# A change to a kernel

A Trainium2 kernel in raw Bass. Each change is traced through the code before it is run; then its result is given, and at the end why.

## The inputs

From the reference program:

~~~python
D_MODEL = 2048
BATCH = 1
SEQ = 256
DEPTH = 2
MIX_WIDTH = D_MODEL
N_MIXERS = 4
GROUP_WIDTH = MIX_WIDTH // N_MIXERS
FN_HEADS = 4
FN_HEAD_DIM = GROUP_WIDTH // FN_HEADS
S5_GROUP_CH = 16
S5_GROUPS = GROUP_WIDTH // S5_GROUP_CH
S5_STATE = 64
HEAD_DIM = 128
ATT_HEADS = GROUP_WIDTH // HEAD_DIM
KV_HEADS = ATT_HEADS // 2
Q_BLOCK = 128
GRID_W = 64
ROPE_THETA = 10000.0
AXIS_ROT_DIM = HEAD_DIM // 2
RW_HEAD_DIM = 64
RW_HEADS = GROUP_WIDTH // RW_HEAD_DIM
RW_DECAY_LORA = 32
RW_AICL_LORA = 32
RW_GATE_LORA = 96
RW_GN_EPS = 64e-5
PEER_HEADS = 8
PEER_KEY_DIM = 128
PEER_HALF = PEER_KEY_DIM // 2
PEER_N_KEYS = 128
PEER_EXPERTS = PEER_N_KEYS * PEER_N_KEYS
PEER_TOPK = 16
PEER_CHUNK = 128
NORM_EPS = 1e-6
COL_SIZES = (GROUP_WIDTH, GROUP_WIDTH, ATT_HEADS * HEAD_DIM, KV_HEADS * HEAD_DIM,
             KV_HEADS * HEAD_DIM, GROUP_WIDTH, GROUP_WIDTH, GROUP_WIDTH, GROUP_WIDTH)
PROJ_WIDTH = sum(COL_SIZES)
kernel_name = 'hymba_style_hybrid_encoder_peer'
~~~

The reference program's inputs, by name, type and shape:

~~~text
x: float32 [1, 256, 2048]
norm_mix: float32 [2, 2048]
w_in: float32 [2, 2048, 4096]
fourier_w: float32 [2, 512, 512]
s5_lam_re: float32 [2, 2, 32, 64]
s5_lam_im: float32 [2, 2, 32, 64]
s5_log_step: float32 [2, 2, 32]
s5_b_re: float32 [2, 2, 32, 64, 16]
s5_b_im: float32 [2, 2, 32, 64, 16]
s5_c_re: float32 [2, 2, 32, 16, 64]
s5_c_im: float32 [2, 2, 32, 16, 64]
s5_d: float32 [2, 32, 16]
s5_w_glu: float32 [2, 512, 512]
attn_q_norm: float32 [2, 128]
attn_k_norm: float32 [2, 128]
rwkv_mu: float32 [2, 4, 2, 512]
rwkv_w0: float32 [2, 2, 512]
rwkv_w1: float32 [2, 2, 512, 32]
rwkv_w2: float32 [2, 2, 32, 512]
rwkv_a0: float32 [2, 2, 512]
rwkv_a1: float32 [2, 2, 512, 32]
rwkv_a2: float32 [2, 2, 32, 512]
rwkv_g1: float32 [2, 512, 96]
rwkv_g2: float32 [2, 96, 512]
rwkv_k_k: float32 [2, 512]
rwkv_k_a: float32 [2, 512]
rwkv_r_k: float32 [2, 8, 64]
rwkv_ln_w: float32 [2, 512]
rwkv_ln_b: float32 [2, 512]
branch_norm: float32 [2, 2048]
w_out: float32 [2, 2048, 2048]
norm_ffn: float32 [2, 2048]
peer_w_query: float32 [2, 2048, 1024]
peer_sub_keys: float32 [2, 8, 2, 128, 64]
peer_u: float32 [2, 16384, 2048]
peer_v: float32 [2, 16384, 2048]
~~~

## The kernel

This version passes the check below. Parts that the changes do not touch are left out, as marked.

~~~python
import math
from contextlib import ExitStack
import numpy as np
import concourse.bass as bass
from concourse import mybir
P = 128
F32 = mybir.dt.float32
U32 = mybir.dt.uint32
ALU = mybir.AluOpType
ACT = mybir.ActivationFunctionType
AX = mybir.AxisListType
DEPTH, SEQ, D = 2, 256, 2048
TB = SEQ // P
KT = D // P
# ... lines 15 to 18 left out
NORM_EPS = 1e-6
HEAD = 128
SCALE = HEAD ** -0.5
S5P, S5C, S5G = 64, 16, 32
CH = 32
NCH = SEQ // CH
CPB = P // CH
RH = 64
PEER_H, KEYS, TOPK = 8, 128, 16
EXPERTS = KEYS * KEYS
HALF_K = 8
WRING = 3
TILES = KEYS
SLOTS = 3
RING = 4
SET, SETS, STEPS = 32, 3, 32
DENSE = SEQ - SET * SETS
ROWS_IN = SETS * 2 * STEPS
GROUP = 4
GROUPS = DENSE // GROUP
# ... lines 39 to 45 stand in the diff
T_A, T_B, T_Q, T_K, T_V, T_R, T_RK, T_RV, T_RZ = 0, 4, 8, 12, 14, 16, 20, 24, 28
ROWS = {}
for _name, _n in (("norm_mix", 16), ("norm_ffn", 16), ("mu", 32), ("w0", 8), ("a0", 8), ("k_k", 4), ("k_a", 4),
                  ("r_k", 4), ("ln_w", 4), ("ln_b", 4), ("branch", 16), ("s5_d", 4), ("q_norm", 1), ("k_norm", 1)):
    ROWS[_name] = (sum(n for _, n in ROWS.values()), _n)
NROWS = sum(n for _, n in ROWS.values())
assert NROWS <= P
MIX_TABLES = ("rot", "cos", "sin", "dft_ch", "dft_seq")
def constants(mixing):
    p = np.arange(P)[:, None]
    q = np.arange(P)[None, :]
    parts = {"ident": p == q, "ones": np.ones((P, P)), "heads": p // RH == q // RH}
    half = HEAD // 2
    parts["rot"] = np.where(p == q + half, -1.0, 0.0) + np.where(p == q - half, 1.0, 0.0)
    t = np.arange(SEQ)
    inv = 10000.0 ** (-np.arange(0, half, 2, dtype=np.float32) / half)
    ang = np.concatenate([(t // 64)[:, None] * inv, (t % 64)[:, None] * inv], axis=-1).astype(np.float32)
    parts["cos"] = np.tile(np.cos(ang).T, (2, 1))
    parts["sin"] = np.tile(np.sin(ang).T, (2, 1))
    ch = 2 * np.pi * p * q / P
    s = 1 / math.sqrt(SEQ * P)
    parts["dft_ch"] = np.concatenate([np.cos(ch), np.sin(ch)], 1) * s
    sq = np.concatenate([2 * np.pi * (p + b * P) * t[None, :] / SEQ for b in range(TB)], 1).reshape(P, TB, SEQ)
    parts["dft_seq"] = np.concatenate([np.cos(sq), -np.sin(sq)], 2).reshape(P, TB * 2 * SEQ)
    s16, s32 = p // 16 == q // 16, p // CH == q // CH
    parts["m16U"], parts["m16L"] = s16 & (q > p), s16 & (q < p)
    parts["mXU"], parts["mXL"] = s32 & ~s16 & (q > p), s32 & ~s16 & (q < p)
    parts["m32U"], parts["m32L"] = s32 & (q > p), s32 & (q < p)
    parts["m32Ui"], parts["m32Li"] = s32 & (q >= p), s32 & (q <= p)
    parts["ident64"] = (p % RH) == np.arange(RH)[None, :]
    parts["iota"] = np.tile(np.arange(KEYS)[None, :], (P, 1))
# ... lines 77 to 82 stand in the diff
    parts = {k: v for k, v in parts.items() if (k in MIX_TABLES) == mixing}
    where, at = {}, 0
    for k, v in parts.items():
        where[k] = (at, at + v.shape[1])
        at += v.shape[1]
    return np.concatenate([np.asarray(v, np.float64) for v in parts.values()], 1).astype(np.float32), where
class Steps:
    def __init__(self, engine, own):
        self.engine, self.own, self.count = engine, own, {}
    def __call__(self, instruction, sem=None, wait=True):
        sem = self.own if sem is None else sem
        instruction.then_inc(sem, 1)
        self.count[sem.name] = self.count.get(sem.name, 0) + 1
        if wait:
            self.engine.wait_ge(sem, self.count[sem.name])
def build(nc, t, out):
    _, where = constants(False)
    whole = ExitStack()
    with whole:
        first_sem = []
        def sem(name):
            s = whole.enter_context(nc.semaphore(name))
            first_sem.append(s)
            return s
        def sb(stack, name, shape, dt=F32):
            return stack.enter_context(nc.sbuf_tensor(name, shape, dt))
# ... lines 109 to 111 left out
        consts = sb(whole, "consts", [P, where["eps_gn"][1]])
        pcol = sb(whole, "pcol", [P, NROWS])
        mus = sb(whole, "mus", [P, 16])
        layer_base = sb(whole, "layer_base", [P, 1])
        def c(name, a=None, b=None):
            lo, hi = where[name]
            return consts[:, lo if a is None else lo + a:hi if b is None else lo + b]
        def col(name, i=0, n=1):
            at = ROWS[name][0] + i
            return pcol[:, at:at + n]
        loaded, base_set, stored = sem("loaded"), sem("base_set"), sem("stored")
        with nc.Block() as block:
            @block.sync
            def _(sp):
                sp.dma_start(consts[:], t["consts"]).then_inc(loaded, 16)
                sp.dma_start(x[:], t["x"][0].rearrange("(b p) d -> p b d", p=P)).then_inc(loaded, 16)
                sp.wait_ge(loaded, 32)
            @block.vector
            def _(dve):
                dve.memset(layer_base[:], 0.0).then_inc(base_set, 1)
                dve.wait_ge(base_set, 1)
        row_in = [sem(f"row_in{i}") for i in range(RING)]
        kept = len(first_sem)
        with nc.Fori(0, DEPTH) as layer:
            rw = ExitStack()
            ycT = sb(rw, "ycT", [P, 16, SEQ])
            low = nc.sbuf_base
            rwT = sb(rw, "rwT", [P, 16, SEQ])
            mix = ExitStack()
            mixT = sb(mix, "mixT", [P, 16, SEQ])
            mixers(nc, t, layer, sem, sb, ps, c, col, x, pcol, mus, mixT, rwT, ycT)
            mix.close()
            arena = sb(rw, "arena", [P, 9 * 1024])
            bank = ps(rw, "bank", [P, 8, 512])
            out_w = {"place": arena[:, 0:8192].rearrange("p (i k n) -> p i k n", i=2, k=HALF_K),
                     "in": [sem(f"out_w_in{i}") for i in range(2)], "used": sem("out_w_used")}
            rwkv(nc, t, layer, sem, sb, bank, c, col, mus, rwT, ycT, arena, out_w)
            KB = 1024
            W = nc.alloc_sbuf_tensor_at("ex_W", [P, TILES, DENSE], F32, offset=low)
            sb(rw, "under_W", [P, (low + 80 * KB - nc.sbuf_base) // 4])
            at = lambda name, shape, kb: nc.alloc_sbuf_tensor_at(name, shape, F32, offset=low + kb * KB)
            query = {"w": at("query_w", [P, WRING, KT, P], 56), "skT": at("skT", [P, PEER_H, KEYS], 4),
                     "sk": at("rt_sk", [P, PEER_H, 2, KEYS // 2], 0), "squares": at("rt_squares", [P, GW], 8),
                     "rms": sb(rw, "rms", [P, 3, TB]), "w_in": [sem(f"query_in{i}") for i in range(WRING)]}
            hT = [ycT[:, 4 * g:4 * g + 4] for g in range(4)]
            route(nc, t, layer, sem, sb, bank, c, col, x, ycT, hT, query, out_w)
            experts(nc, t, layer, sem, sb, bank, c, x, hT, query, W, low, layer_base, row_in)
            rw.close()
            with nc.Block() as block:
                @block.sync
                def _(sp):
                    for s in first_sem[kept:]:
                        sp.sem_clear(s)
        with nc.Block() as block:
            @block.sync
            def _(sp):
                sp.dma_start(out[0].rearrange("(b p) d -> p b d", p=P), x[:]).then_inc(stored, 16)
                sp.wait_ge(stored, 16)
PW = 256
PIECES = [T_B // 2, T_B // 2 + 1] + list(range(T_B // 2)) + list(range(T_B // 2 + 2, T_R // 2)) \
    + [T_RZ // 2, T_RZ // 2 + 1] + list(range(T_R // 2, T_RZ // 2))
PARTS = 4
PARTS_BEFORE = 12
PARTS_BATCH = 5
EL = 16
def mixers(nc, t, layer, sem, sb, ps, c, col, x, pcol, mus, mixT, rwT, ycT):
    rows_in, piece_in = sem("pj_rows_in"), [sem(f"pj_piece_in{i}") for i in range(2)]
    rows_T, cols_ready, tables_in = sem("pj_rows_T"), sem("pj_cols_ready"), sem("mix_tables_in")
    h_ready, hT_mm, hT_ready = sem("pj_h_ready"), sem("pj_hT_mm"), sem("pj_hT_ready")
# ... lines 181 to 190 left out
    with ExitStack() as st:
# ... lines 192 to 201 left out
        hT = sb(st, "pj_hT", [P, KT, SEQ])
# ... lines 203 to 213 left out
        bank = ps(st, "pj_bank", [P, 8, 512])
# ... lines 215 to 238 left out
        with nc.Block() as block:
            def rows_load(engine, which):
                for name, src in which:
                    a, n = ROWS[name]
                    r = src[layer]
# ... lines 244 to 247 left out
            def _(sp):
                rows_load(sp, ROW_SRC)
                for i, name in enumerate(("s5_lam_re", "s5_lam_im")):
                    sp.dma_start(srow[32 * i:32 * i + 32, :],
                                 t[name][layer].rearrange("d (g e) p -> (d g) (e p)", e=2)).then_inc(rows_in, 16)
                sp.dma_start(ls2[64:96, :], t["s5_log_step"][layer].rearrange("d (g e) -> (d g) e", e=2))\
                    .then_inc(rows_in, 16)
                for n, u in enumerate(PIECES):
                    if n == 2:
                        for i, name in enumerate(("s5_b_re", "s5_b_im")):
                            sp.dma_start(raw[:, i].rearrange("p (q h) -> p q h", q=32),
                                         t[name][layer].rearrange("d (g e) p h -> (e p) (d g) h", e=2)).then_inc(raw_in, 16)
                        for i, name in enumerate(("s5_c_re", "s5_c_im")):
                            sp.dma_start(raw[:, 2 + i].rearrange("p (q n) -> p q n", q=8),
                                         t[name][layer].rearrange("d (q g) h p -> (g h) (d q) p", q=GT)).then_inc(raw_in, 16)
                        sp.wait_ge(hT_mm, 8)
                        sp.dma_start(wglu, t["s5_w_glu"][layer].rearrange("(k p) n -> p k n", p=P)).then_inc(wglu_in, 16)
                    if n >= 2:
                        sp.wait_ge(piece_mm, n - 1)
                    sp.dma_start(piece[:, n % 2], t["w_in"][layer][:, u * PW:(u + 1) * PW]
# ... lines 268 to 270 left out
                    if n == left + 1:
                        sp.wait_ge(bu_mm, 16)
                        sp.dma_start(wf, t["fourier_w"][layer].rearrange("(k p) n -> p k n", p=P)).then_inc(w_four_in, 16)
            @block.tensor
            def _(pe):
# ... lines 276 to 290 left out
                def parts(first, count):
                    for part in range(first, min(first + count, PARTS * len(PIECES))):
# ... lines 293 to 298 left out
                        for k in range(8 * kh, 8 * kh + 8):
                            mm = mmul(pj_bank[:, n % 2, m * SEQ:m * SEQ + SEQ], piece[:, n % 2, k, m * P:m * P + P],
                                      hT[:, k, :], start=(m == 0 and k == 0), stop=(k == KT - 1), skip_group_check=True)
                        if r == PARTS - 1:
                            mm.then_inc(piece_mm, 1)
                parts(0, 4)
                pe.wait_ge(raw_in, 64)
                pe.wait_ge(exp_ready, 8)
                for u in range(8):
# ... lines 308 to 316 left out
                    parts(4 + u, 1)
# ... lines 318 to 344 left out
                for i in range(len(order)):
                    for half in range(2):
                        parts(PARTS_BEFORE + PARTS_BATCH * i + PARTS_BATCH // 2 * half, PARTS_BATCH // 2 + half)
# ... lines 348 to 369 left out
                parts(PARTS * left, PARTS)
# ... lines 371 to 408 left out
                parts(PARTS * left + PARTS, PARTS)
# ... lines 410 to 435 left out
                parts(PARTS * left + 2 * PARTS, PARTS)
# ... lines 437 to 528 left out
            def _(dve):
# ... lines 530 to 544 left out
                for b in range(TB):
                    for q in range(4):
                        dve.wait_ge(hT_mm, 4 * b + q + 1)
                        do(V.tensor_tensor(hT[:, 4 * q:4 * q + 4, b * P:b * P + P],
# ... lines 549 to 636 left out
                for i, (ct, d) in enumerate(order):
                    q0 = d * 16 + ct * 4
                    e = slice(None, None, -1) if d else slice(None)
                    dve.wait_ge(table_ready, i + 1)
                    for half in range(2):
                        js = slice(2 * half, 2 * half + 2)
# ... lines 643 to 683 left out
                do(V.tensor_reduce(st8[:, 0], S.rearrange("p h b n -> p (h b) n"), AX.X, ALU.max))
# ... lines 685 to 694 left out
    V, src = nc.vector, rwT[:, 4 * kind + i, :]
# ... lines 696 to 702 left out
def out_piece(nc, t, layer, out_w, engine, i):
    n, kh = OUT_PIECES[i]
    engine.dma_start(out_w["place"][:, i % 2], t["w_out"][layer][kh * HALF_K * P:(kh + 1) * HALF_K * P, n * GW:(n + 1) * GW]
# ... lines 706 to 716 left out
def rwkv(nc, t, layer, sem, sb, bank, c, col, mus, rwT, ycT, arena, out_w):
# ... lines 718 to 733 left out
    with ExitStack() as st:
# ... lines 735 to 738 left out
        low = sb(st, "rw_low", [P, SEQ])
# ... lines 740 to 756 left out
        mats = {n: arena[:, 1024 * i:1024 * i + 1024].rearrange("p (d j k) -> p d j k", d=2, j=4)
                for i, n in enumerate(("NT", "NTo", "Rb", "Aak", "Rk", "N", "N2T", "N2", "W"))}
# ... lines 759 to 775 left out
        with nc.Block() as block:
            @block.sync
            def _(sp):
                for d in range(2):
                    sp.dma_start(w1[:, :, 32 * d:32 * d + 32], t["rwkv_w1"][layer, d].rearrange("(k p) n -> p k n", p=P))\
                        .then_inc(w_in, 16)
                    sp.dma_start(w1[:, :, 64 + 32 * d:96 + 32 * d],
                                 t["rwkv_a1"][layer, d].rearrange("(k p) n -> p k n", p=P)).then_inc(w_in, 16)
                sp.dma_start(g1[:], t["rwkv_g1"][layer].rearrange("(k p) n -> p k n", p=P)).then_inc(w_in, 16)
                for d in range(2):
                    sp.dma_start(w2[32 * d:32 * d + 32, :], t["rwkv_w2"][layer, d]).then_inc(up_in, 16)
                    sp.dma_start(w2[64 + 32 * d:96 + 32 * d, :], t["rwkv_a2"][layer, d]).then_inc(up_in, 16)
                sp.dma_start(g2[:], t["rwkv_g2"][layer]).then_inc(up_in, 16)
                sp.wait_ge(pe_ev, at(PE_EV, GT - 1, "gh1"))
                for i in range(EARLY + 2):
                    if i >= 2:
                        sp.wait_ge(out_w["used"], i - 1)
                    out_piece(nc, t, layer, out_w, sp, i)
            @block.tensor
            def _(pe):
# ... lines 796 to 807 left out
                for i in range(GT):
# ... lines 809 to 818 left out
                    for u in range(4):
                        mmul(bank[:, u, 0:SEQ], w2[32 * u:32 * u + 32, i * P:i * P + P], low[32 * u:32 * u + 32, :],
# ... lines 821 to 825 left out
                for i in range(GT):
# ... lines 827 to 838 left out
                    def pairs(d, left, banks):
                        for b in range(TB):
                            for e in range(2):
                                r = slice(RH * e, RH * e + RH)
# ... lines 843 to 856 left out
                    for d in range(2):
                        dve(("pa1", "pc0")[d])
                        for b in range(TB):
                            for e in range(2):
                                r = slice(RH * e, RH * e + RH)
# ... lines 862 to 889 left out
                    for d in range(2):
                        ev(product(d, 4 + d, mats["N2"], mats["W"]))
# ... lines 892 to 894 left out
                    for d in range(2):
                        act(f"sq4{d}")
                        dve(f"w2{d}")
                        ev(product(d, d, mats["N4"], mats["W"]))
                    for d in range(2):
                        ev(product(d, 2 + d, mats["N4T"], mats["N4"]))
                    for d in range(2):
                        act(f"sq8{d}")
                        dve(f"w4{d}")
                        ev(product(d, 4 + d, mats["N8"], mats["W"]))
                    for d in range(2):
                        dve(f"w8{d}")
                        ev(product(d, d, mats["W"], R))
# ... lines 908 to 910 left out
                    for d in range(2):
                        act(f"no{d}")
                        ev(product(d, 4 + d, mats["W"], Yo))
                    if not last:
                        head_sums(i + 1, 1)
                    for d in range(2):
                        dve(f"z{d}")
                        for b in range(TB):
                            for e in range(2):
                                j, rows = 2 * e + b, slice(RH * e, RH * e + RH)
# ... lines 921 to 928 left out
                    for d in range(2):
# ... lines 930 to 932 left out
                        for b in range(TB):
                            for e in range(2):
                                rows = slice(RH * e, RH * e + RH)
                                for step in ("G", "H: U", "H: V"):
                                    for q in range(CPB):
                                        j, k = 2 * e + b, slice(CH * q, CH * q + CH)
# ... lines 939 to 951 left out
                for n in range(NCH):
                    pe.wait_ge(state_ready, n + 1)
                    if n < NCH - 1:
                        for q in range(Q):
                            for e in range(2):
                                r = slice(RH * e, RH * e + RH)
# ... lines 958 to 960 left out
                    for q in range(Q):
# ... lines 962 to 964 left out
                        for e in range(2):
                            r = slice(RH * e, RH * e + RH)
# ... lines 967 to 989 left out
            def _(act):
# ... lines 991 to 993 left out
                do(A.activation(low[0:64, :], bank[0:64, 0, 0:SEQ], ACT.Tanh), low_out)
                do(A.copy(low[64:128, :], bank[64:128, 0, 0:SEQ]), low_out)
# ... lines 996 to 1060 left out
            def _(dve):
# ... lines 1062 to 1089 left out
                def prepare_2(i):
# ... lines 1091 to 1099 left out
                    for d in range(2):
                        o = slice(None, None, -1) if d else slice(None)
# ... lines 1102 to 1133 left out
                for i in range(GT):
# ... lines 1135 to 1142 left out
                    for name, d, b0 in (("pa", 0, 0), ("pa", 1, 2), ("pc", 0, 4), ("pc", 1, 0)):
                        w = "UL"[d]
                        pe(f"{name}{d}")
                        if name == "pa":
# ... lines 1147 to 1149 left out
                            do(V.tensor_tensor(mats["W"][:, d], mats["NT"][:, d],
# ... lines 1151 to 1161 left out
                    def grow(name):
                        for d in range(2):
                            pe(f"{name}{d}")
                            do(V.tensor_tensor(jk(mats["W"], d), bank[:, (0 if name == "w4" else 4) + d, :],
                                               jk(mats["W"], d), ALU.add), dve_ev, wait=False)
# ... lines 1167 to 1226 left out
def query_piece(nc, t, layer, query, engine, h):
    engine.dma_start(query["w"][:, h % WRING], t["peer_w_query"][layer][:, h * P:(h + 1) * P]
                     .rearrange("(k p) n -> p k n", p=P)).then_inc(query["w_in"][h % WRING], 16)
def query_products(nc, query, bank, hT, h, first, last):
    for k in range(first, last):
        mm = nc.tensor.matmul(bank[:, h % 2, 0:SEQ], query["w"][:, h % WRING, k, :], hT[k // 4][:, k % 4, :], start=(k == 0),
                              stop=(k == KT - 1), skip_group_check=True)
    return mm
def route(nc, t, layer, sem, sb, bank, c, col, x, ycT, hT, query, out_w):
# ... lines 1236 to 1239 left out
    with ExitStack() as st:
        sk, skT, rms, squares = query["sk"], query["skT"], query["rms"], query["squares"]
        ssq = sb(st, "rt_ssq", [P, 2, 4])
        with nc.Block() as block:
            @block.sync
            def _(sp):
                sp.dma_start(sk[:], t["peer_sub_keys"][layer].rearrange("h e k d -> k h e d")).then_inc(small_in, 16)
                for i in range(EARLY + 2, len(OUT_PIECES)):
                    sp.wait_ge(out_w["used"], i - 1)
                    out_piece(nc, t, layer, out_w, sp, i)
                for h in range(WRING):
                    query_piece(nc, t, layer, query, sp, h)
            @block.tensor
            def _(pe):
# ... lines 1254 to 1275 left out
                pe.wait_ge(query["w_in"][0], 16)
                pe.wait_ge(hT_ready, 2)
                query_products(nc, query, bank, hT, 0, 0, 8)
                turn(3)
                pe.wait_ge(hT_ready, 3)
                query_products(nc, query, bank, hT, 0, 8, 12)
# ... lines 1282 to 1297 left out
            def _(dve):
                do = Steps(dve, dve_own)
                V = nc.vector
                def turned(g):
                    dve.wait_ge(turn_mm, g + 1)
                    a = 6 if g == 3 else out_bank(g)
                    do(V.tensor_tensor(hT[g].rearrange("p k (b s) -> p b k s", b=TB),
                                       bank[:, a:a + 2, :].rearrange("p b (k s) -> p b k s", k=4),
                                       col("norm_ffn", 4 * g, 4).unsqueeze(1).unsqueeze(3).to_broadcast([P, TB, 4, P]),
                                       ALU.mult), hT_ready)
                for g in range(4):
                    if g == 3:
                        turned(0)
                        turned(1)
                    dve.wait_ge(out_w["used"], 5 + g)
                    for b in range(TB):
                        xs = x[:, b, g * GW:(g + 1) * GW]
                        do(V.tensor_tensor(xs, bank[:, out_bank(g) + b, :], xs, ALU.add), x_added)
                turned(2)
                turned(3)
                dve.wait_ge(sums_ready, 8)
# ... lines 1319 to 1324 stand in the diff
    q_mm, q_out, score_mm, score_out = [sem("ex_" + n) for n in ("q_mm", "q_out", "score_mm", "score_out")]
    rms_wide, rms_mm, h_scaled = sem("ex_rms_wide"), sem("ex_rms_mm"), sem("ex_h_scaled")
    tile_in, tile_mm, tile_out = [sem(f"ex_tile_in{i}") for i in range(SLOTS)], sem("ex_tile_mm"), sem("ex_tile_out")
    best_ready, exp_ready, picks_ready, picks_mm, picks_out = [sem("ex_" + n) for n in ("best", "exp", "picks", "picks_mm",
                                                                                     "picks_out")]
    hot_ready, gates_mm, gates_put, gates_times, tile_times = [sem("ex_" + n) for n in ("hot", "gates_mm", "gates_put",
# ... lines 1331 to 1336 stand in the diff
        at = lambda name, shape, kb, dt=F32: nc.alloc_sbuf_tensor_at(name, shape, dt, offset=int(low + kb * 1024))
        qT, wide = at("ex_qT", [P, 2, SEQ], 10), at("ex_rms_w", [P, TB, P], 12)
        score = at("score", [P, TB * PEER_H, 2, KEYS], 40)
        ring = sb(st, "ex_tile", [P, SLOTS, KT * P])
        place = sb(st, "ex_row", [P, RING, D])
        h_wide = sb(st, "ex_h_wide", [P, D])
        four = sb(st, "ex_four", [P, 4, P])
        scratch = nc.sbuf_base
        sums = sb(st, "ex_sums", [P, D])
        hot1 = sb(st, "ex_hot1", [P, 2, GROUP, KEYS])
        before_hot = nc.sbuf_base
        hot2 = sb(st, "ex_hot2", [P, 2, GROUP, KEYS])
        act_w = sb(st, "ex_gelu", [P, 2, DENSE])
# ... lines 1350 to 1355 stand in the diff
        over = lambda name, shape, kb, dt=F32: nc.alloc_sbuf_tensor_at(name, shape, dt, offset=int(scratch + kb * 1024))
        left, cand = over("ex_left", [P, 256], 0), over("ex_cand", [P, TOPK, TOPK], 1)
        hot = over("ex_match", [P, 2, TOPK, TOPK], 2)
        rows_f = over("ex_rows_f", [P, PEER_H, TOPK], 4)
        top_v = over("ex_top_v", [P, 2, TOPK], 5)
        top_i = over("ex_top_i", [P, 2, TOPK], 5.125, U32)
        top_f = over("ex_top_f", [P, 2, TOPK], 5.25)
        pos = over("ex_pos", [P, TOPK], 5.375, U32)
        half_u = over("ex_half_u", [P, 2, TOPK], 5.5, U32)
        half_f = over("ex_half_f", [P, 2, TOPK], 5.625)
        total = over("ex_total", [P, TB, 2, PEER_H], 5.75)
        picks = nc.alloc_sbuf_tensor_at("ex_picks", [P, TB, 3, PEER_H, TOPK], F32, offset=before_hot)
# ... lines 1368 to 1373 stand in the diff
                def u_tile(i, slot, free):
# ... lines 1375 to 1384 stand in the diff
                    query_piece(nc, t, layer, query, sp, h)
                whole_laps = TILES // SLOTS
                for i in range(SLOTS):
                    u_tile(i, i, None)
                with sp.Fori(1, whole_laps) as lap:
                    for e in range(SLOTS):
# ... lines 1391 to 1408 stand in the diff
                    for half in range(2):
                        nc.gpsimd.indirect_dma_start(
                            out=place[:, n % RING, half * D // 2:(half + 1) * D // 2], out_offset=None,
# ... lines 1412 to 1417 stand in the diff
                def scores(h):
                    pe.wait_ge(q_out, h + 1)
                    if h:
                        pe.wait_ge(score_out, 2 * h)
                    for b in range(TB):
                        for e in range(2):
                            r = slice(64 * e, 64 * e + 64)
                            mm = mmul(bank[:, 2 + e, b * P:b * P + P], qT[r, h % 2, b * P:b * P + P],
                                      query["skT"][r, h, :], start=(b == 0), stop=True, skip_group_check=True)
                    mm.then_inc(score_mm, 1)
                for h in range(PEER_H):
                    pe.wait_ge(query["w_in"][h % WRING], 16 * (h // WRING + 1))
                    query_products(nc, query, bank, hT, h, 0 if h else 12, KT).then_inc(q_mm, 1)
                    if h == 4:
                        pe.wait_ge(rms_wide, 1)
                        for b in range(TB):
                            mm = tr(bank[:, 7, b * P:b * P + P], wide[:, b, :], c("ident"))
                        mm.then_inc(rms_mm, 1)
                    if h != 1:
                        scores(max(h - 1, 0))
                scores(PEER_H - 1)
                def tile(j):
                    pe.wait_ge(tile_in[j % SLOTS], 16 * (j // SLOTS + 1))
# ... lines 1441 to 1445 left out
                    for k in range(KT):
                        if j == 0 and k % 4 == 0:
                            pe.wait_ge(h_scaled, k // 4 + 1)
                        mm = mmul(o, ring[:, j % SLOTS, k * P:k * P + P], hT[k // 4][:, k % 4, 0:DENSE], start=(k == 0),
                                  stop=(k == KT - 1))
                    mm.then_inc(tile_mm, 1)
                def gates(g):
                    pe.wait_ge(hot_ready, g + 1)
                    if g >= len(G_BANKS):
                        pe.wait_ge(gates_times, g - len(G_BANKS) + 1)
                    for i in range(GROUP):
                        mm = mmul(bank[:, G_BANKS[g % len(G_BANKS)], i * KEYS:i * KEYS + KEYS], hot2[:, g % 2, i, :],
# ... lines 1458 to 1470 left out
                def fold(s, n):
                    pe.wait_ge(sums_ready, s + 1)
                    r = slice(SET * (s + 1), SET * (s + 2))
# ... lines 1474 to 1481 left out
                for j in range(TILES):
                    if 0 <= j - WIDEN_0 < 4:
                        widen(0, j - WIDEN_0)
                    if j == FIRST - 2:
                        pe.wait_ge(picks_ready, TB)
                        pe.wait_ge(wide_out, 3)
                        for i in range(3):
                            for b in range(TB):
                                n = min(P, DENSE - b * P)
                                mm = tr(bank[:, 6, i * DENSE + b * P:i * DENSE + b * P + n],
                                        picks[0:n, b, i].rearrange("p h k -> p (h k)"), c("ident")[0:n, 0:n])
                        mm.then_inc(picks_mm, 1)
                    if 0 <= j - FIRST < GROUPS:
                        gates(j - FIRST)
                    if 0 <= j - WIDEN_1 < 4:
                        widen(1, j - WIDEN_1)
                    if 0 <= j - FOLD_0 < 4:
                        fold(0, j - FOLD_0)
                    tile(j)
# ... lines 1501 to 1507 stand in the diff
                        widen(2, j - WIDEN_2)
                    if j - FOLD_1 in (0, 2, 4, 6):
                        fold(1, (j - FOLD_1) // 2)
                    for m in range(KT):
                        at_, lo = OUT_BANKS[m // 3], m % 3 * DENSE
                        if j == 0 and m % 3 == 0 and at_ in A_BANKS:
                            pe.wait_ge(tile_out, TILES)
                        mm = mmul(bank[:, at_, lo:lo + DENSE], ring[:, i % SLOTS, m * P:m * P + P], W[:, j, :],
                                  start=(j == 0 and m % 3 == 0), stop=(j == TILES - 1), skip_group_check=True)
                        if j == TILES - 1 and (m % 3 == 2 or m == KT - 1):
                            mm.then_inc(out_mm, 1)
                    if j < TILES - 1:
                        mm.then_inc(tile_mm, 1)
                for n in range(4):
                    fold(2, n)
                for n in range(2 * 4):
                    g, b = divmod(n, 2)
                    count = min(P, DENSE - b * P)
                    pe.wait_ge(out_out, max((4 * g + 3) // 3, n % 6 if n < 6 else 0) + 1)
# ... lines 1527 to 1533 left out
            def _(act):
                A = nc.scalar
                def scores_out(h):
                    act.wait_ge(score_mm, h + 1)
                    for b in range(TB):
                        A.activation(score[:, b * PEER_H + h], bank[:, 2:4, b * P:b * P + P], ACT.Copy,
                                     scale=query["rms"][:, 2, b:b + 1]).then_inc(score_out, 1)
# ... lines 1541 to 1546 left out
                def tile(j):
                    act.wait_ge(tile_mm, j + 1)
                    a = bank[:, A_BANKS[j % len(A_BANKS)], 0:DENSE]
                    n = min(max(j - FIRST + 1, 0) * GROUP, DENSE)
                    if n:
                        if j >= FIRST + 2:
                            act.wait_ge(tile_times, j - FIRST - 1)
                        last = A.activation(act_w[:, j % 2, 0:n], a[:, 0:n], ACT.Gelu)
                    if n < DENSE:
                        last = A.activation(W[:, j, n:DENSE], a[:, n:DENSE], ACT.Gelu)
# ... lines 1557 to 1561 left out
                def four_times(s, g):
                    a = DENSE + SET * s
                    A.copy(four[:].rearrange("p k (q s) -> p k q s", q=4),
                           hT[g][:, :, a:a + SET].unsqueeze(2).to_broadcast([P, 4, 4, SET])).then_inc(four_ready, 1)
# ... lines 1566 to 1575 left out
                for j in range(TILES):
                    if j == EXPS_1:
                        exps(1)
                    if j == FIRST - 4:
                        exps(0)
                    if j == FIRST - 2:
                        act.wait_ge(picks_mm, 1)
                        A.copy(picksT[:].rearrange("p a s -> p (a s)"), bank[:, 6, 0:3 * DENSE]).then_inc(picks_out, 1)
                    g = j - FIRST
                    if 0 <= g < GROUPS:
                        act.wait_ge(gates_mm, g + 1)
                        src = bank[:, G_BANKS[g % len(G_BANKS)], :].rearrange("p (c e) -> p e c", c=GROUP)
                        A.copy(W[:, j:TILES, GROUP * g:GROUP * g + GROUP], src[:, j:TILES, :]).then_inc(gates_put, 1)
# ... lines 1589 to 1596 left out
                    if served(j - 1) < STEPS <= served(j):
# ... lines 1598 to 1609 left out
            def _(dve):
# ... lines 1611 to 1619 left out
                def find(b, h):
# ... lines 1621 to 1633 left out
                    do(V.tensor_tensor(hot[:], half_f[:].unsqueeze(3).to_broadcast(three),
                                       c("iota", 0, TOPK).unsqueeze(1).unsqueeze(1).to_broadcast(three), ALU.is_equal))
                    do(V.tensor_tensor(hot[:], hot[:], top_f[:].unsqueeze(2).to_broadcast(three), ALU.mult))
                    do(V.tensor_reduce(picks[:, b, 0:2, h, :], hot[:], AX.X, ALU.add))
# ... lines 1638 to 1641 left out
                def share(b):
                    g = picks[:, b, 2]
                    dve.wait_ge(exp_ready, 2 - b)
                    do(V.tensor_reduce(total[:, b, 0], g, AX.X, ALU.add))
# ... lines 1646 to 1648 left out
                own = lambda s: slice(SET * (s + 1), SET * (s + 2))
                quarter = lambda q: slice(SET * q, SET * q + SET)
                def rows_of():
                    do(V.tensor_scalar(half_on[:], layer_base[:], 0.5, None, ALU.add), wait=False)
                    do(V.scalar_tensor_tensor(rows_f[:], picks[:, 1, 0], float(KEYS), picks[:, 1, 1], ALU.mult, ALU.add))
                    flat = rows_f[:].rearrange("p h k -> p (h k)")
                    for s in range(SETS):
                        for q in range(4):
                            for half, base in enumerate((layer_base, half_on)):
                                V.tensor_scalar(rows[quarter(q), s, half, :], flat[own(s), STEPS * q:STEPS * q + STEPS],
                                                base[own(s), :], 2.0, ALU.add, ALU.mult).then_inc(rows_ready, 1)
                def shares_of():
                    flat = picks[:, 1, 2].rearrange("p h k -> p (h k)")
                    for s in range(SETS):
                        for q in range(4):
                            do(V.tensor_copy(share_w[quarter(q), s, :], flat[own(s), STEPS * q:STEPS * q + STEPS]),
                               wait=(s == SETS - 1 and q == 3))
                def one_hot(g):
                    for i in range(GROUP):
                        n = GROUP * g + i
                        V.tensor_scalar(hot2[:, g % 2, i, :], c("iota"), picksT[:, 1, n:n + 1], None, ALU.is_equal)
# ... lines 1670 to 1675 stand in the diff
                    if step == 0 and table == 0:
                        dve.wait_ge(wide_out, 4 * s + 4)
                    if step == 0 and table == 1:
                        dve.wait_ge(gelu_ready, s + 1)
                        do(V.tensor_tensor(weight[:], dot_gelu[:], share_w[:, s, :], ALU.mult))
                        if s:
                            dve.wait_ge(fold_mm, 4 * s)
                    dve.wait_ge(row_in[n % RING], layer * (32 * ROWS_IN // RING) + 32 * (n // RING + 1))
                    if table == 0:
                        V.tensor_tensor_reduce(out=row, in0=row, in1=h_wide[:], scale=1.0, scalar=0.0, op0=ALU.mult,
                                               op1=ALU.add, accum_out=dot[:, step:step + 1]).then_inc(place_free, 1)
                    elif step == 0:
                        V.tensor_scalar(sums[:], row, weight[:, 0:1], None, ALU.mult).then_inc(place_free, 1)
                    else:
                        dve.wait_ge(place_free, n)
                        V.scalar_tensor_tensor(sums[:], row, weight[:, step:step + 1], sums[:], ALU.mult, ALU.add)\
                            .then_inc(place_free, 1)
                    if step == STEPS - 1:
                        dve.wait_ge(place_free, n + 1)
# ... lines 1695 to 1699 left out
                for b in range(TB):
                    do(V.tensor_copy(wide[:, b, :], query["rms"][:, 2, b:b + 1].to_broadcast([P, P])),
                       rms_wide if b else None, wait=False)
                for h in range(PEER_H):
                    find(1, h)
                    if h == 4:
                        dve.wait_ge(rms_mm, 1)
                        dve.wait_ge(q_mm, PEER_H)
                        for g in range(4):
                            do(V.tensor_tensor(hT[g], hT[g], bank[:, 7, 0:SEQ].unsqueeze(1).to_broadcast([P, 4, SEQ]),
                                               ALU.mult), h_scaled, wait=False)
                over_best(1)
                rows_of()
                for h in range(PEER_H):
                    find(0, h)
                    if h == 3:
                        share(1)
                        shares_of()
                    for n in range(2 * h, 2 * h + 2):
                        serve(n)
                over_best(0)
# ... lines 1721 to 1726 stand in the diff
                for j in range(FIRST, TILES):
                    g = j - FIRST
                    if 0 <= j - FOLD_0 < 4:
                        fold_add(0, j - FOLD_0)
                    if g < GROUPS:
                        dve.wait_ge(gates_put, g + 1)
                        dve.wait_ge(tile_out, j)
                        src = bank[:, G_BANKS[g % len(G_BANKS)], :].rearrange("p (c e) -> p e c", c=GROUP)
                        w = W[:, 0:j, GROUP * g:GROUP * g + GROUP]
                        V.tensor_tensor(w, w, src[:, 0:j, :], ALU.mult).then_inc(gates_times, 1)
                    n = min((g + 1) * GROUP, DENSE)
                    dve.wait_ge(tile_out, j + 1)
                    V.tensor_tensor(W[:, j, 0:n], W[:, j, 0:n], act_w[:, j % 2, 0:n], ALU.mult).then_inc(tile_times, 1)
                    if g + 2 < GROUPS:
# ... lines 1741 to 1746 stand in the diff
                    serve(n)
                for n in range(4):
                    fold_add(2, n)
                for n in range(2 * 4):
                    g, b = divmod(n, 2)
                    count = min(P, DENSE - b * P)
                    dve.wait_ge(back_mm, n + 1)
                    xs = x[0:count, b, g * GW:g * GW + GW]
                    V.tensor_tensor(xs, bank[0:count, OUT_BANKS[n % 6], :], xs, ALU.add).then_inc(x_added, 1)
                V.tensor_scalar(layer_base[:], layer_base[:], float(EXPERTS), None, ALU.add).then_inc(x_added, 1)
                dve.wait_ge(x_added, 2 * 4 + 1)
                dve.wait_ge(fold_added, 4 * SETS)
_INS = ["x", "norm_mix", "w_in", "fourier_w", "s5_lam_re", "s5_lam_im", "s5_log_step", "s5_b_re", "s5_b_im", "s5_c_re",
        "s5_c_im", "s5_d", "s5_w_glu", "attn_q_norm", "attn_k_norm", "rwkv_mu", "rwkv_w0", "rwkv_w1", "rwkv_w2", "rwkv_a0",
        "rwkv_a1", "rwkv_a2", "rwkv_g1", "rwkv_g2", "rwkv_k_k", "rwkv_k_a", "rwkv_r_k", "rwkv_ln_w", "rwkv_ln_b",
        "branch_norm", "w_out", "norm_ffn", "peer_w_query", "peer_sub_keys", "peer_u", "peer_v"]
def kernel(**inputs):
    import concourse.bacc as bacc
    from concourse.bass_utils import run_bass_kernel_spmd
    nc = bacc.Bacc("TRN2", target_bir_lowering=False, num_devices=1)
    arrays = {f"in_{n}": np.ascontiguousarray(inputs[n]) for n in _INS}
    u = np.asarray(inputs["peer_u"]).reshape(DEPTH, TILES, KEYS, KT, P)
# ... lines 1769 to 1775 left out
~~~

## The check

Each version is built for the chip and then run in the instruction-level simulator with its race detector on. The run must end, and the outputs must be finite and agree with the reference within bounds. A version can fail by a data race, a semaphore race, a deadlock, NaN or inf, wrong values, a read of memory that it has not written, or a refusal by the build. The simulator fills memory that was never written with NaN and refuses most reads of bytes that still belong to an earlier tile.

## Change 1, to the kernel above

~~~diff
--- before.py
+++ after.py
@@ -39,7 +39,7 @@
 FIRST = 64
 BEFORE = 30
 WIDEN_0, EXPS_1, WIDEN_1, FOLD_0 = 2, 16, 90, 114
-WIDEN_2, FOLD_1, FOLD_1_AT = 36, 80, 152
+WIDEN_2, FOLD_1, FOLD_1_AT = 28, 64, 151
 A_BANKS = (4, 5, 3)
 G_BANKS = (0, 1, 2)
 OUT_BANKS = (0, 1, 2, 3, 4, 5)
@@ -77,6 +77,7 @@
     parts["fold"] = (p % SET) == np.arange(SET)[None, :]
     parts["even"] = (p // S5C) % 2 == 0
     parts["odd"] = (p // S5C) % 2 == 1
+    parts["lane"] = p
     parts["eps"] = np.full((P, 1), NORM_EPS)
     parts["eps_kk"] = np.full((P, 1), 1e-12)
     parts["eps_gn"] = np.full((P, 1), 64e-5)
@@ -1319,6 +1320,10 @@
                 do(V.tensor_reduce(rms[:, 0], ssq[:], AX.X, ALU.add), sum_ready)
                 dve.wait_ge(rms_ready, 1)
                 do(V.reciprocal(rms[:, 2], rms[:, 1]))
+NOWHERE = 65536.0
+CHUNK = 8
+def rows_ahead(j):
+    return min(served(TILES - SLOTS - 1) + RING - 1 + j, ROWS_IN)
 def served(j):
     return BEFORE + max(j - FIRST + 1, 0) * 9 // 10
 def experts(nc, t, layer, sem, sb, bank, c, x, hT, query, W, low, layer_base, row_in):
@@ -1331,6 +1336,7 @@
                                                                                       "gates_times", "tile_times")]
     four_ready, rows_ready, place_free, dots_ready, gelu_ready, sums_ready = [sem("ex_" + n) for n in ("four", "rows", "place_free", "dots",
                                                                                           "gelu", "sums")]
+    v_in, index_ready = [sem(f"ex_v_in{i}") for i in range(SLOTS)], sem("ex_index")
     wide_mm, wide_out, fold_mm, fold_added = [sem("ex_" + n) for n in ("wide_mm", "wide_out", "fold_mm", "fold_added")]
     out_mm, out_out, back_mm, x_added, dve_own = [sem("ex_" + n) for n in ("out_mm", "out_out", "back_mm", "x_added", "dve")]
     with ExitStack() as st:
@@ -1350,6 +1356,8 @@
         picksT = sb(st, "ex_picksT", [P, 3, DENSE])
         rows = sb(st, "ex_rows", [P, SETS, 2, STEPS], U32)
         half_on = sb(st, "ex_half_on", [P, 1])
+        weighty, expert = sb(st, "ex_weighty", [P, TILES]), sb(st, "ex_expert", [P, TILES])
+        wanted = sb(st, "ex_wanted", [P, TILES], U32)
         share_w = sb(st, "ex_share", [P, SETS, STEPS])
         dot, dot_gelu = sb(st, "ex_dot", [P, STEPS]), sb(st, "ex_dot_gelu", [P, STEPS])
         weight = sb(st, "ex_weight", [P, STEPS])
@@ -1368,6 +1376,7 @@
         best = nc.alloc_sbuf_tensor_at("ex_best", [P, TB, PEER_H, TOPK], F32, offset=before_hot + 3072)
         outT = W[:, 0:KT, :]
         tables = [t[n].rearrange("l e (h d) -> (l e h) d", h=2) for n in ("peer_u", "peer_v")]
+        v_rows = t["peer_v"].rearrange("l e d -> (l e) d")
         with nc.Block() as block:
             @block.sync
             def _(sp):
@@ -1375,10 +1384,6 @@
                     if free is not None:
                         sp.wait_ge(tile_mm, free)
                     sp.dma_start(ring[:, slot, :], t["peer_uT"][layer, i].rearrange("p k e -> p (k e)"))\
-                        .then_inc(tile_in[slot], 16)
-                def v_tile(i, slot, free):
-                    sp.wait_ge(tile_mm, free)
-                    sp.dma_start(ring[:, slot, :], t["peer_v"].rearrange("l (i e) d -> l i e d", e=KEYS)[layer, i])\
                         .then_inc(tile_in[slot], 16)
                 for h in range(WRING, PEER_H):
                     sp.wait_ge(q_mm, h - WRING + 1)
@@ -1391,18 +1396,9 @@
                         u_tile(lap * SLOTS + e, e, lap * SLOTS + (e + 1 - SLOTS))
                 for i in range(whole_laps * SLOTS, TILES):
                     u_tile(i, i % SLOTS, i + 1 - SLOTS)
-                ahead = SLOTS - TILES % SLOTS
-                for i in range(ahead):
-                    v_tile(i, (TILES + i) % SLOTS, TILES + i + 1 - SLOTS)
-                with sp.Fori(0, (TILES - ahead) // SLOTS) as lap:
-                    for e in range(SLOTS):
-                        v_tile(lap * SLOTS + (ahead + e), e, lap * SLOTS + (TILES + ahead + e + 1 - SLOTS))
-                for i in range(ahead + (TILES - ahead) // SLOTS * SLOTS, TILES):
-                    v_tile(i, (TILES + i) % SLOTS, TILES + i + 1 - SLOTS)
             @block.gpsimd
             def _(pool):
-                pool.wait_ge(rows_ready, SETS * 4 * 2)
-                for n in range(ROWS_IN):
+                def gather(n):
                     s, table, step = n // (2 * STEPS), n // STEPS % 2, n % STEPS
                     if n >= RING:
                         pool.wait_ge(place_free, n - RING + 1)
@@ -1412,6 +1408,22 @@
                             in_=tables[table][:, :],
                             in_offset=bass.IndirectOffsetOnAxis(ap=rows[:, s, half, step:step + 1], axis=0))\
                             .then_inc(row_in[n % RING], 16)
+                def v_tile(j):
+                    slot = (TILES + j) % SLOTS
+                    if j % CHUNK == 0:
+                        pool.wait_ge(index_ready, j // CHUNK + 1)
+                    pool.wait_ge(tile_mm, TILES + j + 1 - SLOTS)
+                    nc.gpsimd.indirect_dma_start(
+                        out=ring[:, slot, :], out_offset=None, in_=v_rows[:, :],
+                        in_offset=bass.IndirectOffsetOnAxis(ap=wanted[:, j:j + 1], axis=0),
+                        bounds_check=DEPTH * EXPERTS - 1, oob_is_err=False).then_inc(v_in[slot], 16)
+                pool.wait_ge(rows_ready, SETS * 4 * 2)
+                for n in range(rows_ahead(0)):
+                    gather(n)
+                for j in range(TILES):
+                    v_tile(j)
+                    for n in range(rows_ahead(j), rows_ahead(j + 1)):
+                        gather(n)
             @block.tensor
             def _(pe):
                 mmul, tr = nc.tensor.matmul, nc.tensor.transpose
@@ -1501,7 +1513,7 @@
                 pe.wait_ge(gates_times, GROUPS)
                 for j in range(TILES):
                     i = TILES + j
-                    pe.wait_ge(tile_in[i % SLOTS], 16 * (i // SLOTS + 1))
+                    pe.wait_ge(v_in[i % SLOTS], 16 * (j // SLOTS + 1))
                     if j >= FIRST:
                         pe.wait_ge(tile_times, j - FIRST + 1)
                     if 0 <= j - WIDEN_2 < 4:
@@ -1670,6 +1682,13 @@
                         mm = V.tensor_scalar(hot1[:, g % 2, i, :], c("iota"), picksT[:, 0, n:n + 1],
                                              picksT[:, 2, n:n + 1], ALU.is_equal, ALU.mult)
                     mm.then_inc(hot_ready, 1)
+                def want(i):
+                    some = slice(CHUNK * i, CHUNK * i + CHUNK)
+                    dve.wait_ge(gates_times, GROUPS)
+                    dve.wait_ge(tile_times, max(CHUNK * i + CHUNK - FIRST, 1))
+                    do(V.tensor_reduce(weighty[:, some], W[:, some, :], AX.X, ALU.max, apply_absolute_value=True))
+                    do(V.tensor_scalar(weighty[:, some], weighty[:, some], 0.0, NOWHERE, ALU.is_equal, ALU.mult))
+                    V.tensor_tensor(wanted[:, some], weighty[:, some], expert[:, some], ALU.add).then_inc(index_ready, 1)
                 def serve(n):
                     s, table, step = n // (2 * STEPS), n // STEPS % 2, n % STEPS
                     row = place[:, n % RING, :]
@@ -1721,6 +1740,8 @@
                 for n in range(2 * PEER_H, served(FIRST - 1)):
                     serve(n)
                 share(0)
+                do(V.tensor_scalar(expert[:], c("iota"), float(KEYS), c("lane"), ALU.mult, ALU.add))
+                do(V.tensor_scalar(expert[:], expert[:], layer_base[:], None, ALU.add))
                 dve.wait_ge(picks_out, 1)
                 one_hot(0)
                 one_hot(1)
@@ -1741,6 +1762,10 @@
                         one_hot(g + 2)
                     for n in range(served(j - 1), served(j)):
                         serve(n)
+                    if 0 <= g - GROUPS < (FIRST + GROUPS) // CHUNK:
+                        want(g - GROUPS)
+                for i in range((FIRST + GROUPS) // CHUNK, TILES // CHUNK):
+                    want(i)
                 for n in range(served(TILES - 1), ROWS_IN):
                     if n - FOLD_1_AT in (0, 2, 4, 6):
                         fold_add(1, (n - FOLD_1_AT) // 2)
~~~

### Trace

1. The diff in order.
- Constants: WIDEN_2 36→28, FOLD_1 80→64, FOLD_1_AT 152→151.
- `constants`: a one-column table `lane` = p.
- New NOWHERE, CHUNK = 8, `rows_ahead`. New semaphores `v_in[3]` and `index_ready`.
- New SBUF: `weighty`, `expert` (F32), `wanted` (U32), each [128,128]. New DRAM view `v_rows`.
- SP: `v_tile` and its three loops are removed.
- Pool: the gathers become `gather(n)`, and `v_tile(j)` gathers rows of peer_v into `ring`.
- PE: phase 2 waits on `v_in` instead of `tile_in`.
- DVE: `expert` is computed, and `want(i)` runs at g = 40..52 and then for i = 13..15.

2. Space. Consts columns: 3·128 + 8·128 + 64 + 128 + 32 + 3 + 3 = 1638, so 6552 B. With x 16384, pcol 488, mus 64, layer_base 4 and ycT 16384, `low` is 39876. W adds 81920 and rms 24. The expert stack adds ring 24576, place 32768, h_wide 8192, four 2048, sums 8192, hot1 4096, hot2 4096, act_w 1280, picksT 1920, rows 768, half_on 4, the new three 1536, share 384, dots and weight 384, which is 90244. The total is 212064 B. The Trainium skill's SBUF page gives 224 − 16, about 208 KiB, or about 212,800 B, usable. That leaves about 700 B, and padding the small tensors to 32 B costs about 100. It fits on the printed lines; lines 109 to 111 are left out, and only x is counted from them.

3. Do the overlays move? `picks` (3072 B) and `best` (1024 B) still cover exactly `hot2`'s 4096 B from `before_hot`. The new tensors come after `rows`, and the `over` buffers end near scratch + 6 KB, inside `sums`. No new tensor shares bytes with them.

4. Index values. `expert` = iota·128 + lane, then + layer_base. Column j, partition e gives 128j + e + 16384·layer, at most 32767, exact in fp32. `layer_base` is raised only at the end of the DVE stream and is constant here. NOWHERE + expert lies in 65536..98303, above `bounds_check` = 32767; the largest real index 32767 is still allowed. Every operand is SBUF, pointer scalars are [P,1] fp32, and the output cast to U32 is of an exact integer. Both writes of `expert` go through `do`, which waits.

5. Does a skipped row give a right product? W[e, j, :] is the stationary expert row's 160 gated values; the mask is set only if the maximum absolute value is 0. The ring row then keeps older bytes. Slots (128+j)%3: j=0 is slot 2, j=1 slot 0, j=2 slot 1, and each held full u tiles beforehand (125, 126, 127). Stale bytes are finite weights, and 0 × finite is 0. Nothing unwritten is read.

6. Is W final when `want(i)` reads it? At g = 40, `gates_times` reaches 40 = GROUPS, so columns 0..63 are finished. want(8) covers columns 64..71 and waits tile_times 8; want(12) covers 96..103 and waits 40, with 53 already issued at g = 52. want(15) waits 64 after the loop, where 64 exist. ACT's direct W writes happen only for n < 160, before g = 39, and DVE has waited `tile_out`. The reduce and the mask each wait by `do` before the next reads `weighty`, so the same-engine hazard is closed.

7. `wanted` against the DMA: pool waits index_ready j//8 + 1 before reading column j, and later wants write other columns. The increment sits on the writing instruction.

8. Ring reuse. Pool waits tile_mm ≥ 126 + j. For j=0 that is 126, so u tile 125 in slot 2 was consumed. For j=3 it is 129, so phase-2 tile 0 is done. For j=127 it is 253, so tile 124 is done; increments reach 128 + 127 = 255. PE waits v_in ≥ 16(j//3 + 1): j=0,1,2 expect 16 on three different semaphores, j=3 expects 32 on slot 2. Only one DMA per slot is in flight, since the next needs the PE product. The removed SP waits are the same numbers. `tile_in` now serves only the u tiles. All new semaphores are made by `sem` after `kept`, so they are cleared per layer.

9. Can the pool's single order deadlock the first phase? served(124) = 30 + 61·9//10 = 84, so rows_ahead(0) = 87. Gather 86 needs place_free 83, which DVE reaches by j = 124. DVE serves up to served(127) = 30 + 57 = 87, so rows 0..86, all gathered before any v tile. Thus the loop ends, and want(0) at j = 104 is not held up by the pool.

10. Second phase: gather(87+j) follows v_tile(j), which needs phase-2 tile j−3. PE's widen(2) at j=28 presumably needs set 1's dots, row 95: gather 95 follows v_tile(8), earlier. DVE blocks at row 128 on wide_out 12 until PE passes j=31. Place_free 128 then admits gather 131, thus v_tile(0..45), beyond 31. No cycle.

11. fold(1,0) at PE j=64 waits sums_ready 2, row 127: gather 127 follows v_tile(40). DVE blocks before row 151 on that fold: place_free 151 admits gather 154 and v_tile 68, and PE at 64 needs only tile 64. Next, 153 against PE j=66: gathers to 156, v_tile 70. 155 against j=68: v_tile 72. 157 against j=70: v_tile 74. In reverse, should PE at j=66 wait for the earlier fold_add, DVE needs row 150, gathered after v_tile(63). At j=70 DVE needs row 154, after v_tile(67). Both already issued. The wait at n=160 for fold_mm 8 comes after 157. The bodies of fold and widen and the ACT tail are left out; only their order against tiles changed.

12. End: rows_ahead hits 192 at j=104, so all rows are gathered there, and v tiles 105..127 run freely. index_ready reaches 16, and the last wait needs 16.

13. Does reading W in want(0), want(1) race with `outT` over W[:, 0:16]? The chain want → index_ready → v DMA → v_in → PE → out_mm precedes the output copies. Ordered.

14. Gather form: destination [128, 2048], one index per partition, offsets on axis 0 of a [32768, 2048] view. Issued from gpsimd, as the skill requires for indirect DMA. Repeated source rows do not occur. The Trainium skill does not say what a bounds-skipped row does to the completion count; the risk stays there and in the builder accepting `apply_absolute_value`.

15. Weighing: no fault was found on the printed lines. The riskiest access is the partial refill of `ring` by the pool, closed by `pool.wait_ge(tile_mm, TILES + j + 1 - SLOTS)` and by the zero weights for skipped rows. The interleaving of gathers and tiles leaves slack at each block. The forecast is a pass, with leftover doubt on the about 700 bytes of space and the unseen fold bodies.

Verdict before the run: it passes the check (chance of passing: 80 in 100).

### Result

The version failed with a semaphore race.

~~~text
SemaphoreRace: Pool (I-14536) drains, which waits for semaphore $221 ex_v_in1 to reach 1344, the software DGE's count for the DMAs it queued on it, but the semaphore is at 672 after being decremented or cleared without a dma_reset: on hardware Pool is still waiting (dma_reset the semaphore before clearing it).
~~~

## Trying a fix

The message sets two counts for `ex_v_in1` against each other: 1344 increments that the software DGE has queued, and 672, where the semaphore stands. Slot 1 serves j = 2, 5, ..., 125, which is 42 gathers or 672 a layer; two layers give 1344. The change creates `v_in` inside `experts`, after `kept`, so SP's `sem_clear` loop zeroes it after layer 0 while the DGE's count runs on. Step 8 counts that clearing as sound. A repair must keep these semaphores uncleared and raise PE's waits by what earlier layers added: 688 for slots 2 and 0, 672 for slot 1. `row_in`, on the other printed Pool gathers, already works so. Creating `v_in` beside it follows that pattern; `index_ready` counts DVE increments and can stay cleared.

~~~diff
--- before.py
+++ after.py
@@ -133,4 +133,5 @@
                 dve.wait_ge(base_set, 1)
         row_in = [sem(f"row_in{i}") for i in range(RING)]
+        v_in = [sem(f"ex_v_in{i}") for i in range(SLOTS)]
         kept = len(first_sem)
         with nc.Fori(0, DEPTH) as layer:
@@ -157,5 +158,5 @@
             hT = [ycT[:, 4 * g:4 * g + 4] for g in range(4)]
             route(nc, t, layer, sem, sb, bank, c, col, x, ycT, hT, query, out_w)
-            experts(nc, t, layer, sem, sb, bank, c, x, hT, query, W, low, layer_base, row_in)
+            experts(nc, t, layer, sem, sb, bank, c, x, hT, query, W, low, layer_base, row_in, v_in)
             rw.close()
             with nc.Block() as block:
@@ -1327,5 +1328,5 @@
 def served(j):
     return BEFORE + max(j - FIRST + 1, 0) * 9 // 10
-def experts(nc, t, layer, sem, sb, bank, c, x, hT, query, W, low, layer_base, row_in):
+def experts(nc, t, layer, sem, sb, bank, c, x, hT, query, W, low, layer_base, row_in, v_in):
     q_mm, q_out, score_mm, score_out = [sem("ex_" + n) for n in ("q_mm", "q_out", "score_mm", "score_out")]
     rms_wide, rms_mm, h_scaled = sem("ex_rms_wide"), sem("ex_rms_mm"), sem("ex_h_scaled")
@@ -1337,5 +1338,5 @@
     four_ready, rows_ready, place_free, dots_ready, gelu_ready, sums_ready = [sem("ex_" + n) for n in ("four", "rows", "place_free", "dots",
                                                                                           "gelu", "sums")]
-    v_in, index_ready = [sem(f"ex_v_in{i}") for i in range(SLOTS)], sem("ex_index")
+    index_ready = sem("ex_index")
     wide_mm, wide_out, fold_mm, fold_added = [sem("ex_" + n) for n in ("wide_mm", "wide_out", "fold_mm", "fold_added")]
     out_mm, out_out, back_mm, x_added, dve_own = [sem("ex_" + n) for n in ("out_mm", "out_out", "back_mm", "x_added", "dve")]
@@ -1514,5 +1515,5 @@
                 for j in range(TILES):
                     i = TILES + j
-                    pe.wait_ge(v_in[i % SLOTS], 16 * (j // SLOTS + 1))
+                    pe.wait_ge(v_in[i % SLOTS], layer * (16 * len(range(j % SLOTS, TILES, SLOTS))) + 16 * (j // SLOTS + 1))
                     if j >= FIRST:
                         pe.wait_ge(tile_times, j - FIRST + 1)
~~~

With `v_in` made before `kept`, nothing clears it, so the semaphore and the DGE's count should both end at 1344 for slot 1 and 1376 for the others. PE's first wait in layer 1 becomes 688 + 16 on slot 2, which only a new gather can meet. The number of semaphores and the SBUF total stay the same. The new risk is a wait on PE that depends on `layer`, a form printed only for DVE. A value error hidden by the stop is also possible; a pass is likely. Chance of passing: 86 in 100.

The patched version passed the check.

The run confirms the repair: the build accepts the waits on `layer` for PE, both layers end, and the values agree; the patched version was not run on a chip. The patch cures the fault, since `v_in` is no longer cleared and its counts carry over to the next layer. It gives up no overlap and no part of the change. The words "A repair must keep these semaphores uncleared" are too strict: the message also names a `dma_reset` before the clear, which was not tried. The five hunks are one repair and were tested only together. The printed lines show no other Pool DMA semaphore to mend.

## Why change 1 failed

The deciding rule comes from the message: a semaphore that the software DGE counts may not be decremented or cleared without a `dma_reset` if a later Pool drain waits for it to reach that count. Before the change, the v loads were issued from SP and signalled `tile_in`, so the clear touched no software-DGE count; the Pool gathers were protected because `row_in` is made before `kept`. By the message, a chip would be harmed, with Pool left waiting; no chip run is shown.

The trace in hindsight. Step 8 went wrong. It says "All new semaphores are made by `sem` after `kept`, so they are cleared per layer" and takes that as the closing fact, when it is the fault. It assumed without checking that a semaphore counted by the software DGE may be cleared like one counted by an engine.

The printed code hinted otherwise. `row_in`, the semaphore of the existing Pool gathers, is made just before `kept`, and its wait carries `layer * (32 * ROWS_IN // RING)`. The change moved the v loads from SP to Pool, yet left their new semaphore under the per-layer clear. The Trainium skill's DMA page says to dedicate a semaphore that is 0 at first DMA use and to wait for multiples of 16; the contrast with `row_in` was the evidence to follow.

Step 12 is slightly off: `rows_ahead(104)` is 191, and 192 is reached at 105, although the last gather does follow `v_tile(104)`. Step 6 says that ACT's direct writes to W end before g = 39. That holds for the Gelu writes, but `A.copy(W[:, j:TILES, ...])` still writes W at g = 39, and the DVE's wait on `gates_put` covers it. The gather positions in steps 9, 10 and 11 hold. Step 14 placed the remaining risk on skipped rows and on `apply_absolute_value`; the message blames neither, and the patched version passes with both in place.

To carry over. For each DMA on Pool's software DGE, moved there or new, check whether its completion semaphore is cleared or decremented without a `dma_reset`, and compare it with how existing Pool DMA semaphores such as `row_in` are kept and waited on.
